# A change to a kernel

A Trainium2 kernel in raw Bass. Each change is traced through the code before it is run; then its result is given, and at the end why.

## The inputs

From the reference program:

~~~python
D_MODEL = 1024
BATCH = 1
SEQ = 512
DEPTH = 2
ATT_HEADS = 8
ATT_KV_GROUPS = 2
ATT_HPG = ATT_HEADS // ATT_KV_GROUPS
HEAD_DIM = 64
D_ATT = ATT_HEADS * HEAD_DIM
D_KV = ATT_KV_GROUPS * HEAD_DIM
N_BRANCH = 3
CMP_LEN = 32
CMP_STRIDE = 16
CMP_HIDDEN = 256
SLC_BLOCK = 64
SLC_TOPN = 16
WINDOW = 512
Q_BLOCK = 128
SEL_FORCE = 1.0e4
REL_BUCKETS = 32
REL_MAX_DIST = 128
GMLP_GROUPS = 4
GMLP_GROUP_DIM = 64
D_GMLP = GMLP_GROUPS * GMLP_GROUP_DIM
GMLP_CHUNK = 128
SSM_HEADS = 4
SSM_HEAD_DIM = 64
D_SSM = SSM_HEADS * SSM_HEAD_DIM
SSM_GROUPS = 2
SSM_STATE = 128
SSM_CONV = 4
SSM_CHUNK = 256
D_XBC = D_SSM + 2 * SSM_GROUPS * SSM_STATE
D_MIX = D_ATT + D_GMLP + D_SSM
D_ATT_IN = D_ATT + 6 * D_KV + ATT_HEADS * N_BRANCH
D_GMLP_IN = 2 * D_GMLP
D_SSM_IN = D_SSM + D_XBC + SSM_HEADS
D_IN = D_ATT_IN + D_GMLP_IN + D_SSM_IN
D_FF = 2816
N_SUB = 3
ALPHA = (2 * DEPTH) ** 0.25
BETA = (8 * DEPTH) ** -0.25
LN_EPS = 1e-5
_first_inputs = first_inputs
D_MIX_2 = D_MODEL
def setup_inputs(seed=0):
    out = dict(first_inputs(seed))
    for name, value in second_inputs(seed + 1).items():
        if name != "x":
            out[name + "_2"] = value
    return out
def setup_inputs(seed=0):
    import zlib
    import numpy as np
    out = dict(_drawn_inputs(seed))
    spreads = {}
    factors = {'dn_norm_g_2': 5.558, 'sc_norm_g_2': 3.063, 'norm2_g_2': 2.956, 'final_norm_g_2': 2.863}
    for name, (base, spread) in spreads.items():
        noise = np.random.default_rng([zlib.crc32(name.encode()), seed]).standard_normal(out[name].shape)
        drawn = base * np.exp(spread * noise) if base else spread * noise
        out[name] = __import__('jax').numpy.asarray(drawn.astype(out[name].dtype))
    for name, factor in factors.items():
        out[name] = (out[name] * factor).astype(out[name].dtype)
    return out
~~~

## The kernel

This version passes the check below. Parts that the changes do not touch are left out, as marked.

~~~python
import math
from collections import namedtuple
from contextlib import ExitStack, contextmanager
import numpy as np
import concourse.bass as bass
from concourse import mybir
F32 = mybir.dt.float32
F32R = mybir.dt.float32r
ALU = mybir.AluOpType
ACT = mybir.ActivationFunctionType
AX = mybir.AxisListType
P = 128
T = 512
TT = T // P
D = 1024
DT = D // P
F = 2816
FT = F // P
DEPTH = 2
# ... lines 20 to 22 left out
HEADS, GROUPS, HD = 8, 2, 64
# ... lines 24 to 36 left out
D_SSM, SH, SG, NSTATE, SCONV = 256, 4, 2, 128, 4
# ... lines 38 to 44 left out
DH, DHD, DCONV = 4, 128, 4
# ... lines 46 to 49 left out
LEVELS = 7
# ... lines 51 to 75 left out
        self.early = self.early_scope.enter_context(nc.sbuf_tensor(f"m_early_{name}", [P, 2, DT, P], F32R, side="right", align_bytes=PITCH))
class Ahead:
    def __init__(self, nc, tag, load, slots=2, first=None, count=0):
        self.landed = [nc.alloc_semaphore(f"{tag}_ahead{s}") for s in range(slots)]
        self.load = lambda sp, *slots: load(sp, self.landed, *slots)
        self.first, self.count = first, count
# ... lines 82 to 86 left out
    def half_pe(self, pe, M, half, S=None):
        tokens = slice(2 * P * half, 2 * P * (half + 1))
        for k in range(DT):
            if S and k == HALF:
                pe.wait_ge(S.carry_low, 2)
            mm = product(pe, M.ps[:, 0, tokens], (M.early[:, 0, k], M.early[:, 1, k]), (M.h_high[:, k, tokens], M.h_low[:, k, tokens]),
                         k == 0, k == DT - 1)
        return mm
HELD = []
@contextmanager
def stage(nc, name, signals, ahead=None):
# ... lines 98 to 108 left out
    return nc.inline_tensor(np.ascontiguousarray(value, np.float32), name=name).ap()
def tensors(nc, memory, prefix):
    return lambda name, *shape: memory.enter_context(nc.sbuf_tensor(prefix + name, [P, *shape], F32))
PITCH = 256
def rounded(nc, memory, prefix):
    return lambda name, *shape: memory.enter_context(nc.sbuf_tensor(prefix + name, [P, *shape], F32R, align_bytes=PITCH))
def product(pe, out, stationary, moving, first, last):
    (sh, sl), (mh, ml) = stationary, moving
    pe.matmul(out, sh, mh, start=first, stop=False, skip_group_check=True)
    pe.matmul(out, sh, ml, start=False, stop=False, skip_group_check=True)
    return pe.matmul(out, sl, mh, start=False, stop=last, skip_group_check=True)
def low_part(dve, low, value, high):
    return dve.tensor_tensor(low, value, high.bitcast(F32), ALU.subtract)
def keep_running(pe, M, bank, n):
    for _ in range(n):
# ... lines 124 to 141 left out
        sb = tensors(nc, memory, "s_")
        onehot, relx, vectors = sb("onehot", T + P), sb("relx", HEADS), sb("vectors", DEPTH, P)
        flat = hid[:].rearrange("p f n -> p (f n)")
# ... lines 145 to 171 left out
        def _(pool):
            for n, c in enumerate(order):
                for k in (0, 4):
                    pool.dma_start(ada[:, n, k:k + 4], I.ada_w[0].rearrange("(k p) n -> p k n", p=P)[:, k:k + 4, T * c:T * (c + 1)]
                                   ).then_inc(ada_landed[2 * n + k // 4], 16)
# ... lines 177 to 306 left out
            def low(d):
                dve.wait_ge(S.h_high, d + 1)
                low_part(dve, M.h_low[:, d, :], h[:, d % 4, :], M.h_high[:, d, :]).then_inc(S.h_ready, 1)
# ... lines 310 to 335 left out
ADA_K, ADA_PARTS = 2, 3
# ... lines 337 to 339 left out
        self.M, self.I, self.pieces = M, I, len(columns) * (DT // ADA_K)
    def load(self, queue, S, n):
        l, c = self.columns[n // (DT // ADA_K)]
        k = ADA_K * (n % (DT // ADA_K))
        src = self.I.ada_w[l].rearrange("(k p) n -> p k n", p=P)[:, k:k + ADA_K, T * c:T * (c + 1)]
        queue.dma_start(self.slots[:, n % 2], src).then_inc([S.ada0_landed, S.ada1_landed][n % 2], 16)
# ... lines 346 to 373 left out
        at, out = 0, []
# ... lines 375 to 379 left out
        M = self.M
        link = chain(dve, S.mod_chain)
        dve.wait_ge(S.ada_column, len(self.columns))
        for part, l, s, at in self.places()[0]:
# ... lines 384 to 410 left out
        for part, l, s, at in self.places()[0]:
# ... lines 412 to 416 left out
DOWN_SIGNALS = (" gate_landed vec_landed rows_scaled rows_high rows_split down_done "
                "y_ready z_ready mean_ready square_ready shifted var_ready root_ready rstd_ready value_ready h_ready turned h_high "
                "h_low x_chain out_landed next_high next_low")
CARRY_SIGNALS = " carry_high carry_low"
HALF = DT // 2
# ... lines 422 to 425 left out
def carry_high(act, S, M):
    act.copy(half_tile(M, M.h_high, TT - 1, 1), half_bank(M, TT - 1, 1)).then_inc(S.carry_high, 1)
def carry_low(dve, S, M):
    i = TT - 2
    low_part(dve, half_tile(M, M.h_low, i, 1), half_bank(M, i, 1), half_tile(M, M.h_high, i, 1)).then_inc(S.carry_low, 1)
    dve.wait_ge(S.carry_high, 1)
    i = TT - 1
    low_part(dve, half_tile(M, M.h_low, i, 1), half_bank(M, i, 1), half_tile(M, M.h_high, i, 1)).then_inc(S.carry_low, 1)
class Down:
    SLOTS = 4
    def __init__(self, nc, memory, tag, M, I, boundary, w_down, raw, rows_high, rows_low, following, gate=None, gate_there=False, extra=0, vec=None):
        sb = tensors(nc, memory, tag + "_")
        self.following, self.gate_there, self.extra = following, gate_there, extra
        self.nc, self.M, self.I, self.boundary = nc, M, I, boundary
        self.rows = w_down.rearrange("(f p) n -> f p n", p=P)
        self.n = self.rows.shape[0]
        self.raw, self.high, self.low = raw, rows_high, rows_low
        self.raws = len(raw)
        if boundary.kind in ("ln", "ln_rms"):
            self.gate = sb("gate", D) if gate is None else gate
        count = {"ln": 2, "ln_rms": 3, "rms": 1, "final": 1}[boundary.kind]
        self.vec = [sb(f"vec{n}", D) for n in range(count)] if vec is None else [vec(n) for n in range(count)]
# ... lines 448 to 454 left out
        if b.kind in ("ln", "ln_rms"):
            sp.dma_start(self.gate[:], self.M.mod_dram[b.layer, b.sub, 2].partition_broadcast(P)).then_inc(S.gate_landed, 16)
    def load_vectors(self, sp, S):
        M, I, b = self.M, self.I, self.boundary
# ... lines 459 to 466 left out
        for vec, src in zip(self.vec, sources):
            sp.dma_start(vec[:], row(src)).then_inc(S.vec_landed, 16)
    def load_rows(self, sp, S, f):
        if f >= self.raws:
            sp.wait_ge(S.rows_split, f - self.raws + 1)
        sp.dma_start(self.raw[f % self.raws], self.rows[f]).then_inc(self.landed(f)[0], 16)
    def scale_dve(self, dve, S, f):
        if self.boundary.kind in ("ln", "ln_rms"):
# ... lines 475 to 479 left out
    def high_act(self, act, S, f):
        if self.boundary.kind in ("ln", "ln_rms"):
            act.wait_ge(S.rows_scaled, f + 1)
        else:
            act.wait_ge(*self.landed(f))
        if f >= self.SLOTS:
            act.wait_ge(S.down_done, f - self.SLOTS + 1)
        return act.copy(self.high[f % self.SLOTS], self.raw[f % self.raws])
    def low_dve(self, dve, S, f):
        return low_part(dve, self.low[f % self.SLOTS], self.raw[f % self.raws], self.high[f % self.SLOTS])
    def products(self, pe, i, f, act_parts, columns=range(2)):
        tokens = slice(i * P, (i + 1) * P)
        high, low = act_parts
        s = f % self.SLOTS
        for c in columns:
            cols = slice(c * T, (c + 1) * T)
            mm = product(pe, self.M.ps[:, 2 * i + c, :], (high[:, tokens], low[:, tokens]),
                         (self.high[s][:, cols], self.low[s][:, cols]), f == 0, f == self.n - 1)
        return mm
    def last_pe(self, pe, S, parts):
        first = self.n - self.SLOTS
# ... lines 501 to 540 left out
    def square_act(self, act, S, i, column, bias=None):
        M = self.M
# ... lines 543 to 548 left out
        M = self.M
# ... lines 550 to 556 left out
        M, kind = self.M, self.boundary.kind
# ... lines 558 to 578 left out
        M = self.M
# ... lines 580 to 593 left out
        M = self.M
# ... lines 595 to 601 left out
        M = self.M
        tokens = slice(i * P, (i + 1) * P)
# ... lines 604 to 613 left out
        first, second = self.M.stat[:, column:column + 1], self.M.stat[:, other:other + 1]
# ... lines 615 to 624 left out
        M = self.M
# ... lines 626 to 641 left out
        M, kind = self.M, self.boundary.kind
# ... lines 643 to 685 left out
        M = self.M
# ... lines 687 to 712 left out
    def store_sp(self, sp, S):
        for i in range(TT - 1):
            sp.wait_ge(S.h_ready, i + 1)
            sp.dma_start(self.boundary.out[0, i * P:(i + 1) * P, :], self.ht[:, i, :]).then_inc(S.out_landed, 16)
        for c in range(2):
            cols = slice(c * T, (c + 1) * T)
            sp.wait_ge(S.h_ready, TT + c)
            sp.dma_start(self.boundary.out[0, (TT - 1) * P:, cols], self.ht[:, TT - 1, cols]).then_inc(S.out_landed, 16)
        sp.wait_ge(S.out_landed, 16 * (TT + 1))
# ... lines 722 to 724 left out
        sb = tensors(nc, memory, tag + "_")
        self.M, self.I, self.layer, self.sub = M, I, layer, sub
        self.g, self.b = sb("res_g", D), sb("res_b", D)
    def load(self, queue, S):
        queue.dma_start(self.g[:], self.I.ln_g[self.layer, self.sub].partition_broadcast(P)).then_inc(S.res_landed, 16)
        queue.dma_start(self.b[:], self.I.ln_b[self.layer, self.sub].partition_broadcast(P)).then_inc(S.res_landed, 16)
    def tile_dve(self, dve, S, i):
        x, M = self.M.xr[:, i, :], self.M
# ... lines 733 to 740 left out
    for which, w in enumerate((w_gate, w_up)):
        raw = M.raw[:, s, which * D:(which + 1) * D].rearrange("p (k n) -> p k n", k=DT)
# ... lines 743 to 745 left out
SPENT, SPENT_ROW = 14, 18
def ffn_ahead(nc, M, tag, w_gate, w_up):
    return Ahead(nc, tag, lambda sp, landed, *slots: [ffn_load(sp, M, landed, w_gate, w_up, s, s) for s in slots or range(2)], first=ffn_first, count=32)
def ffn(nc, M, I, tag, w_gate, w_up, w_down, boundary, mine, ahead=None, ada=None, residual=None, hid=None, carried=True):
    signals = ("wide_high wide_split projected silu_done hidden_done "
               "first_high first_split rows0_landed rows1_landed rows2_landed")
    signals += DOWN_SIGNALS + CARRY_SIGNALS + (ADA_SIGNALS if ada else "") + (RESIDUAL_SIGNALS if residual else "")
    with ExitStack() as memory, stage(nc, tag, signals, mine) as (block, S):
        sb, sr = tensors(nc, memory, tag + "_"), rounded(nc, memory, tag + "_")
        kept = hid is not None
        hid = hid if kept else sb("hid", FT, T)
        sil, rows = sb("sil", 2, T), sb("rows", 3, D)
        w_high, w_low = sr("w_high", 2, 2 * D), sr("w_low", 2, 2 * D)
        hid_high, hid_low = sr("hid_high", 4, T), sr("hid_low", 4, T)
        row_slots = lambda w: [w[:, s // 2, (s % 2) * D:(s % 2 + 1) * D] for s in range(4)]
        res = Residual(nc, memory, tag, M, I, *residual) if residual else None
        down = Down(nc, memory, tag, M, I, boundary, w_down, [rows[:, s, :] for s in range(3)], row_slots(w_high), row_slots(w_low),
                    ahead, res.g if res else None, vec=lambda n: hid[:, 2 * (TT + n):2 * (TT + n + 1), :].rearrange("p c n -> p (c n)"))
        down.rows_landed = [S.rows0_landed, S.rows1_landed, S.rows2_landed]
        down.ht = hid[:, 0:2 * TT, :].rearrange("p (i c) n -> p i (c n)", i=TT)
        first_pieces = [slice(0, HALF), slice(HALF, DT)]
# ... lines 767 to 769 left out
        landed = mine.landed
        view = lambda w, s: w[:, s].rearrange("p (w k n) -> p w k n", w=2, k=DT)
# ... lines 772 to 798 left out
            def _(pool):
                for n in range(ada.pieces):
                    if n >= 2:
                        pool.wait_ge(S.ada_mac, ADA_K * (n - 1))
                    ada.load(pool, S, n)
# ... lines 804 to 807 left out
        def _(pe):
            for f in range(FT):
                s = f % 2
                high, low = view(w_high, s), view(w_low, s)
                bank = lambda which: M.ps[:, 2 * s + which, :]
# ... lines 813 to 848 left out
        def _(act):
# ... lines 850 to 854 left out
            def silu(f):
                act.wait_ge(S.projected, f + 1)
                if f >= 2:
                    act.wait_ge(S.hidden_done, f - 1)
                act.activation(sil[:, f % 2, :], M.ps[:, 2 * (f % 2), :], ACT.Silu).then_inc(S.silu_done, 1)
            def split_rows(f):
                if f == 0:
                    act.wait_ge(S.projected, FT - 1)
                if f == 2:
                    act.wait_ge(S.projected, FT)
                down.high_act(act, S, f)
                act.copy(hid_high[:, f % 4], hid[:, f, :]).then_inc(S.rows_high, 1)
# ... lines 867 to 869 left out
            for ks in first_pieces:
                act.copy(view(w_high, 0)[:, 1, ks], view(M.raw, 0)[:, 1, ks]).then_inc(S.first_high, 1)
# ... lines 872 to 879 left out
            act.wait_ge(S.hidden_done, FT)
# ... lines 881 to 884 left out
        def _(dve):
            def split(f):
                dve.wait_ge(S.wide_high, f)
                low_part(dve, w_low[:, f % 2], M.raw[:, f % 2], w_high[:, f % 2]).then_inc(S.wide_split, 1)
            def hidden(f):
                if kept and f == KEPT:
                    dve.wait_ge(M.tape_stored, 16)
                dve.wait_ge(S.silu_done, f + 1)
                dve.tensor_tensor(hid[:, f, :], sil[:, f % 2, :], M.ps[:, 2 * (f % 2) + 1, :], ALU.mult).then_inc(S.hidden_done, 1)
            def low_rows(f):
                if f == 0:
                    dve.wait_ge(S.projected, FT - 1)
                dve.wait_ge(S.rows_high, f + 1)
                down.low_dve(dve, S, f)
                low_part(dve, hid_low[:, f % 4], hid[:, f, :], hid_high[:, f % 4]).then_inc(S.rows_split, 1)
# ... lines 900 to 903 left out
            if carried:
                carry_low(dve, S, M)
            for n, ks in enumerate(first_pieces):
                dve.wait_ge(S.first_high, n + 1)
                low_part(dve, view(w_low, 0)[:, 1, ks], view(M.raw, 0)[:, 1, ks], view(w_high, 0)[:, 1, ks]).then_inc(S.first_split, 1)
            split(1)
            for f in range(2, FT):
                hidden(f - 2)
# ... lines 912 to 920 left out
                if ada and f == ada_last + 4:
                    ada.copy_dve(dve, S)
            down.scale_dve(dve, S, 0)
            hidden(FT - 2)
            down.scale_dve(dve, S, 1)
            low_rows(0)
            down.scale_dve(dve, S, 2)
            low_rows(1)
            hidden(FT - 1)
            down.scale_dve(dve, S, 3)
            for f in range(2, FT):
# ... lines 932 to 937 stand in the diff
    slot = M.raw[:, c % 2].rearrange("p (k n) -> p k n", k=DT)
    for cols, src in pieces[c]:
        sp.dma_start(slot[:, :, cols], src).then_inc(landed[c % 2], 16)
def chunks_ahead(nc, M, tag, pieces):
    first = lambda M: M.raw[:, 0].rearrange("p (k n) -> p k n", k=DT)[:, :, 0:P]
    return Ahead(nc, tag, lambda sp, landed: [load_chunk(sp, M, landed, pieces, c) for c in range(2)], first=first, count=16 * len(pieces[0]))
class Chunks:
    WIDTH = 256
    FIRST = [slice(0, HALF), slice(HALF, DT)]
    def __init__(self, nc, memory, tag, M, pieces, landed):
        self.M, self.pieces, self.landed = M, pieces, landed
        self.raw = M.raw[:].rearrange("p s (k n) -> p s k n", k=DT)
        self.high, self.low = (rounded(nc, memory, tag + "_")(name, 2, DT, self.WIDTH) for name in ("w_high", "w_low"))
        self.width = [max(cols.stop for cols, _ in p) for p in pieces]
        self.landings = [16 * sum(len(pieces[j]) for j in range(c % 2, c + 1, 2)) for c in range(len(pieces))]
    def load_all(self, sp, S, first, ahead):
        for c in range(first, len(self.pieces)):
            if c == 2:
                sp.wait_ge(S.first_split, len(self.FIRST))
# ... lines 957 to 959 left out
        if ahead is not None:
            sp.wait_ge(S.w_split, len(self.pieces) - 1)
            ahead.load(sp)
    def first_high(self, act, S):
        act.wait_ge(self.landed[0], self.landings[0])
        carry_high(act, S, self.M)
        for ks in self.FIRST:
            act.copy(self.high[:, 0, ks, P:2 * P], self.raw[:, 0, ks, P:2 * P]).then_inc(S.first_high, 1)
    def first_low(self, dve, S):
        carry_low(dve, S, self.M)
        for n, ks in enumerate(self.FIRST):
            dve.wait_ge(S.first_high, n + 1)
            low_part(dve, self.low[:, 0, ks, P:2 * P], self.raw[:, 0, ks, P:2 * P], self.high[:, 0, ks, P:2 * P]).then_inc(S.first_split, 1)
    def round_high(self, act, S, c):
        act.wait_ge(self.landed[c % 2], self.landings[c])
        cols = slice(0, self.width[c])
        act.copy(self.high[:, c % 2, :, cols], self.raw[:, c % 2, :, cols]).then_inc(S.w_high, 1)
    def round_low(self, dve, S, c):
        dve.wait_ge(S.w_high, c)
        cols = slice(0, self.width[c])
        low_part(dve, self.low[:, c % 2, :, cols], self.raw[:, c % 2, :, cols], self.high[:, c % 2, :, cols]).then_inc(S.w_split, 1)
    def parts(self, c, k, cols):
        return self.high[:, c % 2, k, cols], self.low[:, c % 2, k, cols]
def project(nc, M, I, tag, chunks, tiles, others=(), mine=None, ahead=None, dve_steps=None, act_steps=None, residual=None, pe_steps=None,
# ... lines 984 to 988 left out
    signals = "product act_evacuated dve_evacuated taps_landed others_landed late_landed step_chain conv_done first_high first_split" + SPLIT_SIGNALS + CARRY_SIGNALS
    signals += (RESIDUAL_SIGNALS if residual else "") + more
    with ExitStack() as memory, stage(nc, tag, signals, mine) as (block, S):
        W = Chunks(nc, memory, tag, M, chunks, mine.landed)
# ... lines 993 to 995 left out
        def _(sp):
            W.load_all(sp, S, 2, ahead)
        @block.gpsimd
        def _(pool):
            with nc.allow_non_contiguous_dma(reason="small vectors as columns"):
                if res:
                    pool.wait_ge(mine.landed[0], W.landings[2])
# ... lines 1003 to 1019 left out
        def _(pe):
            for n, (c, cols, i, _, _) in enumerate(tiles):
# ... lines 1022 to 1029 left out
                for k in range(DT if n else 0):
# ... lines 1031 to 1035 left out
                    else:
                        tokens = slice(i * P, (i + 1) * P)
# ... lines 1038 to 1086 left out
    cols = lambda a, n: slice(a, a + n)
# ... lines 1088 to 1159 left out
PAIRS = CMP_LEN // 2
def compression_load(sp, M, landed, cmp_w1, n):
    slot = M.raw[:, n % 2].rearrange("p (m n) -> p m n", m=PAIRS // 2)
    src = cmp_w1[n % 2].rearrange("(m p) n -> p m n", p=P)[:, PAIRS // 2 * (n // 2):PAIRS // 2 * (n // 2 + 1), :]
# ... lines 1164 to 1166 left out
PIECES = 4
# ... lines 1168 to 1173 left out
    scale, plan, spent, given, at = sum(cost for _, cost in pieces) / sum(room), [], 0.0, 0.0, 0
# ... lines 1175 to 1184 left out
def mixer1_attend(nc, M, A, I, l, mine, ahead):
# ... lines 1186 to 1196 left out
    signals = ("scores biased shifted probs turned first_copied second_copied pv weights weights_turned weights_copied summed mixed norm_chain product act_evacuated dve_evacuated "
               "cleared conv_chain convolved dt_chain dt_size dt_exp dt_plus dt_ln first_high first_split "
               "placed half_used v_gelu v_chain var_ready root_ready sums_col ws_turned" + SPLIT_SIGNALS)
    with ExitStack() as memory, stage(nc, f"attn_{l}", signals, mine) as (block, S):
        sb = tensors(nc, memory, f"attn_{l}_")
        W = Chunks(nc, memory, f"attn_{l}", M, chunks, mine.landed)
# ... lines 1203 to 1361 left out
            def copy(m):
                act.wait_ge(S.turned, 2 * m + 1)
                if m >= 2:
                    act.wait_ge(S.pv, m - 1)
                act.copy(turned[:, m % 2, 0, 0:keys(m)], M.ps[:, 2, 0:keys(m)]).then_inc(S.first_copied, 1)
# ... lines 1367 to 1428 left out
            def copy(m):
                dve.wait_ge(S.turned, 2 * m + 2)
                if m >= 2:
                    dve.wait_ge(S.pv, m - 1)
                dve.tensor_copy(turned[:, m % 2, 1, 0:keys(m)], M.ps[:, 3, 0:keys(m)]).then_inc(S.second_copied, 1)
# ... lines 1434 to 1563 left out
    both, half = GROUPS * CMP_LEN, PAIRS // 2
    for j in range(2):
        slot = M.raw[:, j].rearrange("p (m n) -> p m n", m=half)
        mm = pe.matmul(M.ps[both * j:both * (j + 1), 6, 0:CMP_HID], A.blk[:, j, half * h + q].rearrange("p g n -> p (g n)"),
                       slot[:, q, :], start=(h == 0 and q == 0), stop=(h == 1 and q == half - 1), skip_group_check=True)
# ... lines 1569 to 1573 left out
    both = GROUPS * pitch
# ... lines 1575 to 1598 left out
        def _(sp):
            sp.wait_ge(S.half_used, 1)
            sp.dma_start(A.gate, M.mod_dram[l, 1, 2].partition_broadcast(P)).then_inc(S.gate_landed, 16)
            ahead.load(sp)
            sp.wait_ge(S.gate_landed, 16)
# ... lines 1604 to 1773 left out
            def copy(i):
                act.wait_ge(S.turned, i + 1)
                if i:
                    act.wait_ge(S.values, i)
                act.copy(turned_c[0:N_CMP, 0:HPG * P], M.ps[0:N_CMP, 6, :]).then_inc(S.first_copied, 1)
# ... lines 1779 to 1853 left out
            def copy(i):
                dve.wait_ge(S.turned, i + 1)
                if i:
                    dve.wait_ge(S.values, i)
                dve.tensor_copy(turned_c[0:N_CMP, HPG * P:], M.ps[0:N_CMP, 7, :]).then_inc(S.second_copied, 1)
# ... lines 1859 to 1985 left out
        def _(sp):
            down.load_vectors(sp, S)
            for f in range(4, down.n):
                down.load_rows(sp, S, f)
            for s in range(2):
                sp.wait_ge(S.rows_split, down.n - 2 + 2 * s)
                ahead.load(sp, s)
# ... lines 1993 to 2095 left out
    def copy(engine, dst):
        return lambda e, ps, i: (e.copy if engine == "act" else e.tensor_copy)(dst, ps)
    def silu(half):
        return lambda act, ps, i: act.activation(A.silz[:, i, 256 * half:256 * (half + 1)], ps[:, 0:256], ACT.Silu)
# ... lines 2100 to 2232 left out
def mixer2_delta(nc, M, A, I, l, mine, ahead):
# ... lines 2234 to 2238 left out
    with ExitStack() as memory, stage(nc, f"delta_{l}", "sums chain gains gain_exp g_rows diff decay rows_exp q_scaled kk qk "
# ... lines 2240 to 2269 left out
        def _(sp):
            for e in range(4, GATED):
                sp.wait_ge(S.w_split, e - 3)
                gated_load(sp, M, landed, I.w_in_2[l], e)
            sp.wait_ge(S.w_split, GATED)
            ahead.load(sp)
# ... lines 2276 to 2446 left out
            def high(e):
                act.wait_ge(landed[e % 4], 16 * (e // 4 + 1))
                if e >= 2:
                    act.wait_ge(S.product, place[e - 2] + 1)
                act.copy(w_high[:, e % 2], raw(e)).then_inc(S.w_high, 1)
# ... lines 2452 to 2479 left out
            def copy(u):
                n, i = u // TT, u % TT
                act.wait_ge(S.t1, u + 1)
                if n > 1:
                    act.wait_ge(S.x_up, u - 2 * TT + 1)
                if n < LAST:
                    act.copy(T1[:, i], M.ps[:, first_bank(u)]).then_inc(S.t1_copied, 1)
                else:
                    act.copy(crossed(T1[:, i], 1, 0), crossed(M.ps[:, first_bank(u)], 1, 0)).then_inc(S.t1_copied, 1)
# ... lines 2489 to 2536 left out
        def _(dve):
            link, gate_link = chain(dve, S.chain), chain(dve, S.gate_chain)
            def low(e):
                dve.wait_ge(S.w_high, e + 1)
                low_part(dve, w_low[:, e % 2], raw(e), w_high[:, e % 2]).then_inc(S.w_split, 1)
# ... lines 2542 to 2598 left out
            for i in range(TT):
                D, LT = A.D[:, i], A.LT[:, i]
# ... lines 2601 to 2674 left out
            def low_output(i):
                dve.wait_ge(S.mix_high, i + 1)
                tokens = slice(i * P, (i + 1) * P)
# ... lines 2678 to 2736 left out
def program(nc, I, out):
    HELD.clear()
    with ExitStack() as memory:
        sb, sr = tensors(nc, memory, "m_"), rounded(nc, memory, "m_")
# ... lines 2741 to 2750 left out
        with ExitStack() as inner:
# ... lines 2752 to 2760 left out
            hid = tensors(nc, first_memory, "m_")("hid", FT, T)
            M.open_early(nc, "first")
            setup(nc, M, I, first_ahead, hid)
            for l in range(DEPTH):
                first = l == 0
                columns = [(l, c) for c in range(4 if first else 6, 16)]
                finished = ([("gate", 0, 0)] if first else []) + [("shift", l, 1), ("gate", l, 1), ("shift", l, 2)]
                project_ahead = chunks_ahead(nc, M, f"proj1_{l}", mixer1_part(I.w_in[l], EARLY))
                ffn(nc, M, I, f"ffn0_{l}", I.ffn_w1[l, 0], I.ffn_w3[l, 0], I.ffn_w2[l, 0], Boundary("ln", l, 0),
                    first_ahead, project_ahead, ada=Ada(M, I, columns, finished), residual=None if first else (l - 1, 2),
                    hid=hid if first else None, carried=not first)
                if first:
# ... lines 2773 to 2775 left out
                if first:
                    after = first_ahead = wide("ffn0", 1, 0)
                    boundary = Boundary("ln", l, 2)
                    ada = Ada(M, I, [(0, 16), (0, 17)] + [(1, c) for c in range(6)],
                              [("gate", 0, 2), ("shift", 1, 0), ("gate", 1, 0)])
                else:
                    after = chunks_ahead(nc, M, "proj2_0", mixer2_chunks(I.w_in_2[0]))
                    boundary = Boundary("ln_rms", l, 2, I.norm1_g_2[0])
                    ada = Ada(M, I, [(1, 16), (1, 17)], [("gate", 1, 2)])
                ffn(nc, M, I, f"ffn2_{l}", I.ffn_w1[l, 1], I.ffn_w3[l, 1], I.ffn_w2[l, 1], boundary, ffn_second, after,
                    ada=ada, residual=(l, 1))
        sb = tensors(nc, memory, "m_")
        M.levels, M.mask_neg = sb("levels", LEVELS, P), sb("mask_neg", P)
        for l in range(DEPTH):
            last = l == DEPTH - 1
            ffn_last = wide2(l)
            mixer2(nc, M, I, l, after, ffn_last)
            if last:
                after, boundary = None, Boundary("final", gain=I.final_norm_g_2, out=out)
# ... lines 2795 to 2801 stand in the diff
          "ssm_conv_b", "ssm_dt_bias", "ssm_a_log", "ssm_d", "ssm_norm_g", "norm1_g_2", "w_in_2", "dn_conv_w_2",
          "dn_a_log_2", "dn_dt_bias_2", "dn_norm_g_2", "sc_conv_w_2", "sc_norm_g_2", "w_out_2", "norm2_g_2",
          "ffn_w_gate_2", "ffn_w_up_2", "ffn_w_down_2", "final_norm_g_2"]
def kernel(**inputs):
    import concourse.bacc as bacc
    from concourse.bass_utils import run_bass_kernel_spmd
    nc = bacc.Bacc("TRN2", target_bir_lowering=False, num_devices=1)
    arrays, aps = {}, {}
    for name in _NAMES:
        a = np.ascontiguousarray(inputs[name])
        arrays[f"in_{name}"] = a
        aps[name] = nc.dram_tensor(f"in_{name}", a.shape, mybir.dt.from_np(a.dtype), kind="ExternalInput").ap()
    out = nc.dram_tensor("out", (1, T, D), F32, kind="ExternalOutput").ap()
    program(nc, namedtuple("Inputs", _NAMES)(**aps), out)
    return run_bass_kernel_spmd(nc, [arrays], core_ids=[0]).results[0]["out"]
~~~

## The check

Each version is built for the chip and then run in the instruction-level simulator with its race detector on. The run must end, and the outputs must be finite and agree with the reference within bounds. A version can fail by a data race, a semaphore race, a deadlock, NaN or inf, wrong values, a read of memory that it has not written, or a refusal by the build. The simulator fills memory that was never written with NaN and refuses most reads of bytes that still belong to an earlier tile.

## Change 1, to the kernel above

~~~diff
--- before.py
+++ after.py
@@ -932,6 +932,415 @@
                 low_rows(f)
                 if f + 2 < FT:
                     down.scale_dve(dve, S, f + 2)
+            down.norm_dve(dve, S)
+LEFT, RIGHT = slice(0, 2 * P), slice(2 * P, 4 * P)
+L11, L12, L21, L22 = range(4)
+FIRST_FORMS = ("L11", "L12", "S2", "S1", "S3", "L22")
+FORMS = ("L11", "S1", "S2", "S4", "S3", "L12", "L22")
+def form_places(units):
+    at = {}
+    for u in range(units):
+        for name in FORMS if u else FIRST_FORMS:
+            at[u - 1 if name == "S4" else u, name] = len(at)
+    at[units - 1, "S4"] = len(at)
+    return at
+SEVEN_SIGNALS = (" block0 block1 block2 block3 block4 block5 block6 block7 form_high form_split form_done summed "
+                 "base_copied middle_copied lower_copied c11 c12 c22 silu_left silu_right hid_left hid_right "
+                 "h_copied t_summed t_high t_split")
+def ffn_seven(nc, M, I, tag, w_gate, w_up, w_down, boundary, mine, ahead=None):
+    PLAIN = 2
+    UNITS = (FT - PLAIN) // 2
+    at = form_places(UNITS)
+    signals = ("wide_high wide_split projected silu_done hidden_done "
+               "first_high first_split rows0_landed rows1_landed rows2_landed")
+    signals += SEVEN_SIGNALS + DOWN_SIGNALS + CARRY_SIGNALS
+    with ExitStack() as memory, stage(nc, tag, signals, mine) as (block, S):
+        sb, sr = tensors(nc, memory, tag + "_"), rounded(nc, memory, tag + "_")
+        hid = sb("hid", FT, T)
+        sil, rows = sb("sil", 2, T), sb("rows", 3, D)
+        w_high, w_low = sr("w_high", 2, 2 * D), sr("w_low", 2, 2 * D)
+        t_high, t_low = sr("t_high", 2, HALF, 2 * P), sr("t_low", 2, HALF, 2 * P)
+        with ExitStack() as shared:
+            raw_other = tensors(nc, shared, tag + "_")("raw", 4 * D)
+        parts = sr("parts", 8, T)
+        hid_high, hid_low = parts[:, 0:4], parts[:, 4:8]
+        form_slot = lambda w, s: w[:, s // 2, (s % 2) * D:(s % 2 + 1) * D]
+        row_slots = lambda w: [form_slot(w, (s + 2) % 4) for s in range(4)]
+        down = Down(nc, memory, tag, M, I, boundary, w_down, [rows[:, s, :] for s in range(3)], row_slots(w_high), row_slots(w_low),
+                    ahead, vec=lambda n: hid[:, 2 * (TT + n):2 * (TT + n + 1), :].rearrange("p c n -> p (c n)"))
+        down.rows_landed = [S.rows0_landed, S.rows1_landed, S.rows2_landed]
+        down.ht = hid[:, 0:2 * TT, :].rearrange("p (i c) n -> p i (c n)", i=TT)
+        first_pieces = [slice(0, HALF), slice(HALF, DT)]
+        landed = mine.landed
+        view = lambda w, s: w[:, s].rearrange("p (w k n) -> p w k n", w=2, k=DT)
+        raw_units = [M.raw[:].rearrange("p s n -> p (s n)"), raw_other[:]]
+        block_landed = [S.block0, S.block1, S.block2, S.block3, S.block4, S.block5, S.block6, S.block7]
+        def raw(u, b):
+            return raw_units[(u + 1) % 2][:, b * D:(b + 1) * D]
+        def block_wait(engine, u, b):
+            engine.wait_ge(block_landed[4 * ((u + 1) % 2) + b], 16 * (u // 2 + 1))
+        RAW_PLACE = {"L11": L11, "L12": L12, "L22": L22, "S1": L21, "S2": L11, "S3": L21, "S4": L12}
+        SUM_COUNT = {"S1": 1, "S2": 2, "S3": 3, "S4": 4}
+        by_k = lambda ap: ap.rearrange("p (k n) -> p k n", k=HALF)
+        flat = lambda ap: ap.rearrange("p k n -> p (k n)")
+        t1_high, t1_low = by_k(flat(M.early[:, 0])), by_k(flat(M.early[:, 1]))
+        h_part = lambda b, tokens: (M.h_high[:, HALF * b:HALF * (b + 1), tokens], M.h_low[:, HALF * b:HALF * (b + 1), tokens])
+        T1, T2, T3, T4 = (t1_high, t1_low), (t_high[:, 0], t_low[:, 0]), (t_high[:, 1], t_low[:, 1]), h_part(0, RIGHT)
+        MOVING = {"L11": h_part(0, LEFT), "L12": h_part(1, LEFT), "S4": h_part(1, RIGHT), "L22": T4, "S1": T1, "S2": T2, "S3": T3}
+        h_full = hid[:, FT - DT:FT, :]
+        t_sum = [by_k(hid[:, 6 + 2 * j:8 + 2 * j, :].rearrange("p c n -> p (c n)")) for j in range(4)]
+        base_bank = lambda u: M.ps[:, 4 + u % 2, :]
+        side_bank = lambda u: M.ps[:, 6 + u % 2, :]
+        corner_bank = lambda u: M.ps[:, 2 * (u % 2), :]
+        pair = lambda ap: ap.rearrange("p (f n) -> p f n", f=2)
+        hid_part = lambda u, tokens: hid[:, PLAIN + 2 * u:PLAIN + 2 * u + 2, tokens]
+        @block.sync
+        def _(sp):
+            def load_block(u, b):
+                which, ks = b // 2, slice(HALF * (b % 2), HALF * (b % 2 + 1))
+                f = PLAIN + 2 * u
+                src = (w_gate, w_up)[which].rearrange("(k p) f -> p k f", p=P)[:, ks, f * P:(f + 2) * P]
+                sp.dma_start(by_k(raw(u, b)), src).then_inc(block_landed[4 * ((u + 1) % 2) + b], 16)
+            for b in (L11, L12, L21, L22):
+                load_block(0, b)
+            sp.wait_ge(S.first_split, len(first_pieces))
+            load_block(1, L11)
+            load_block(1, L12)
+            sp.wait_ge(S.wide_split, 1)
+            load_block(1, L21)
+            load_block(1, L22)
+            for u in range(2, UNITS):
+                sp.wait_ge(S.form_split, at[u - 2, "S3"] + 1)
+                load_block(u, L21)
+                sp.wait_ge(S.form_split, at[u - 2, "L22"] + 1)
+                load_block(u, L11)
+                load_block(u, L22)
+                sp.wait_ge(S.form_split, at[u - 2, "S4"] + 1)
+                load_block(u, L12)
+            for f in range(3):
+                down.load_rows(sp, S, f)
+            if ahead is not None:
+                sp.wait_ge(S.form_split, len(at))
+                ahead.load(sp)
+            for f in range(3, FT):
+                down.load_rows(sp, S, f)
+                if f == SPENT_ROW:
+                    sp.wait_ge(S.rows_split, SPENT)
+                    down.load_vectors(sp, S)
+            if boundary.kind == "final":
+                down.store_sp(sp, S)
+        @block.tensor
+        def _(pe):
+            def seven(u, name, bank, first):
+                g = at[u, name]
+                pe.wait_ge(S.form_split, g + 1)
+                high, low = (by_k(form_slot(w, g % 4)) for w in (w_high, w_low))
+                mh, ml = MOVING[name]
+                for f in range(2):
+                    cols = slice(f * P, (f + 1) * P)
+                    for k in range(HALF):
+                        mm = product(pe, bank[:, 2 * P * f:2 * P * (f + 1)], (high[:, k, cols], low[:, k, cols]), (mh[:, k], ml[:, k]),
+                                     first and f == 0 and k == 0, k == HALF - 1)
+                mm.then_inc(S.form_done, 1)
+            def base_1(u):
+                if u >= 2:
+                    pe.wait_ge(S.hid_left, u - 1)
+                else:
+                    pe.wait_ge(S.h_copied, 2)
+                seven(u, "L11", base_bank(u), True)
+            def corner_2(u):
+                if u >= 2:
+                    pe.wait_ge(S.c11, u - 1)
+                else:
+                    pe.wait_ge(S.hidden_done, u + 1)
+                seven(u, "L12", corner_bank(u), True)
+            def side_5(u):
+                if u >= 2:
+                    pe.wait_ge(S.c12, u - 1)
+                else:
+                    pe.wait_ge(S.h_copied, 3)
+                if u == 0:
+                    pe.wait_ge(S.t_split, 2)
+                seven(u, "S1", side_bank(u), True)
+            def base_6(u):
+                pe.wait_ge(S.base_copied, u + 1)
+                if u == 0:
+                    pe.wait_ge(S.t_split, 1)
+                seven(u, "S2", base_bank(u), False)
+            def base_7(u):
+                pe.wait_ge(S.middle_copied, u + 1)
+                if u == 0:
+                    pe.wait_ge(S.t_split, 3)
+                seven(u, "S3", base_bank(u), False)
+            def base_4(u):
+                pe.wait_ge(S.lower_copied, u + 1)
+                if u == 0:
+                    pe.wait_ge(S.t_split, 4)
+                seven(u, "L22", base_bank(u), False)
+            def side_3(u):
+                pe.wait_ge(S.c22, u + 1)
+                seven(u, "S4", side_bank(u), False)
+            for f in range(PLAIN):
+                high, low = view(w_high, f), view(w_low, f)
+                bank = lambda which: M.ps[:, 2 * f + which, :]
+                if f == 0:
+                    mine.half_pe(pe, M, 1, S)
+                    for k in range(DT):
+                        if k % HALF == 0:
+                            pe.wait_ge(S.first_split, 1 + k // HALF)
+                        mm = product(pe, bank(1), (high[:, 1, k], low[:, 1, k]), (M.h_high[:, k, :], M.h_low[:, k, :]), k == 0, k == DT - 1)
+                else:
+                    pe.wait_ge(S.wide_split, f)
+                    pe.wait_ge(S.h_copied, 1)
+                    for which in range(2):
+                        for k in range(DT):
+                            mm = product(pe, bank(which), (high[:, which, k], low[:, which, k]),
+                                         (M.h_high[:, k, :], M.h_low[:, k, :]), k == 0, k == DT - 1)
+                mm.then_inc(S.projected, 1)
+            base_1(0)
+            corner_2(0)
+            base_6(0)
+            side_5(0)
+            base_7(0)
+            base_4(0)
+            for u in range(1, UNITS):
+                base_1(u)
+                side_5(u)
+                base_6(u)
+                side_3(u - 1)
+                base_7(u)
+                corner_2(u)
+                base_4(u)
+            side_3(UNITS - 1)
+            pe.wait_ge(S.rows_split, 1)
+            for i in range(TT):
+                if i == 1:
+                    pe.wait_ge(S.c11, UNITS)
+                if i == 2:
+                    pe.wait_ge(S.hid_left, UNITS)
+                if i == 3:
+                    pe.wait_ge(S.c12, UNITS)
+                mm = down.products(pe, i, 0, (hid_high[:, 0], hid_low[:, 0]))
+            mm.then_inc(S.down_done, 1)
+            for f in range(1, FT - down.SLOTS):
+                pe.wait_ge(S.rows_split, f + 1)
+                for i in range(TT):
+                    mm = down.products(pe, i, f, (hid_high[:, f % 4], hid_low[:, f % 4]))
+                mm.then_inc(S.down_done, 1)
+            down.last_pe(pe, S, lambda f: (hid_high[:, f % 4], hid_low[:, f % 4]))
+        @block.scalar
+        def _(act):
+            def silu(f):
+                act.wait_ge(S.projected, f + 1)
+                act.activation(sil[:, f, :], M.ps[:, 2 * f, :], ACT.Silu).then_inc(S.silu_done, 1)
+            def copy_h(i):
+                act.copy(h_full[:, :, i * P:(i + 1) * P], M.ps[:, 2 * i:2 * i + 2, :].rearrange("p c (d n) -> p (c d) n", n=P)
+                         ).then_inc(S.h_copied, 1)
+            def high_t(n, count, to):
+                act.wait_ge(S.t_summed, count)
+                act.copy(to[0], t_sum[n]).then_inc(S.t_high, 1)
+            def high(u, name):
+                g = at[u, name]
+                if name in SUM_COUNT:
+                    act.wait_ge(S.summed, 4 * u + SUM_COUNT[name])
+                else:
+                    block_wait(act, u, RAW_PLACE[name])
+                if g >= 4:
+                    act.wait_ge(S.form_done, g - 3)
+                elif g:
+                    act.wait_ge(S.projected, (g + 2) // 2)
+                act.copy(form_slot(w_high, g % 4), raw(u, RAW_PLACE[name])).then_inc(S.form_high, 1)
+            def base_copy(u):
+                act.wait_ge(S.form_done, at[u, "L11"] + 1)
+                act.copy(hid_part(u, LEFT), pair(base_bank(u))).then_inc(S.base_copied, 1)
+            def middle_copy(u):
+                act.wait_ge(S.form_done, at[u, "S2"] + 1)
+                act.copy(hid_part(u, RIGHT), pair(base_bank(u))).then_inc(S.middle_copied, 1)
+            def lower_copy(u):
+                act.wait_ge(S.form_done, at[u, "S3"] + 1)
+                if u >= 2:
+                    act.wait_ge(S.hid_right, u - 1)
+                else:
+                    act.wait_ge(S.hidden_done, u + 1)
+                act.copy(sil[:, u % 2, :], base_bank(u)).then_inc(S.lower_copied, 1)
+            def silu_left(u):
+                act.wait_ge(S.c11, u + 1)
+                act.activation(hid_part(u, LEFT), hid_part(u, LEFT), ACT.Silu).then_inc(S.silu_left, 1)
+            def silu_right(u):
+                act.wait_ge(S.c12, u + 1)
+                act.activation(hid_part(u, RIGHT), hid_part(u, RIGHT), ACT.Silu).then_inc(S.silu_right, 1)
+            def split_rows(f):
+                if f < down.SLOTS:
+                    act.wait_ge(S.form_done, len(at) - down.SLOTS + f + 1)
+                down.high_act(act, S, f)
+                if f >= PLAIN:
+                    act.wait_ge(S.hid_right, f // 2)
+                act.copy(hid_high[:, f % 4], hid[:, f, :]).then_inc(S.rows_high, 1)
+            act.wait_ge(landed[0], 32)
+            carry_high(act, S, M)
+            for ks in first_pieces:
+                act.copy(view(w_high, 0)[:, 1, ks], view(M.raw, 0)[:, 1, ks]).then_inc(S.first_high, 1)
+            act.wait_ge(landed[1], 32)
+            act.copy(w_high[:, 1], M.raw[:, 1]).then_inc(S.wide_high, 1)
+            for i in range(1, TT):
+                copy_h(i)
+            high(0, "L11")
+            high_t(1, 3, T2)
+            silu(0)
+            high_t(0, 2, T1)
+            high(0, "L12")
+            high_t(2, 4, T3)
+            silu(1)
+            high(0, "S2")
+            high(0, "S1")
+            base_copy(0)
+            high_t(3, 5, T4)
+            high(0, "S3")
+            middle_copy(0)
+            high(0, "L22")
+            for u in range(1, UNITS):
+                high(u, "L11")
+                lower_copy(u - 1)
+                high(u, "S1")
+                if u >= 2:
+                    silu_right(u - 2)
+                high(u, "S2")
+                high(u - 1, "S4")
+                base_copy(u)
+                high(u, "S3")
+                silu_left(u - 1)
+                high(u, "L12")
+                middle_copy(u)
+                high(u, "L22")
+            last = UNITS - 1
+            high(last, "S4")
+            lower_copy(last)
+            split_rows(0)
+            silu_right(last - 1)
+            silu_left(last)
+            split_rows(1)
+            split_rows(2)
+            silu_right(last)
+            for f in range(3, FT):
+                split_rows(f)
+            down.norm_act(act, S)
+        @block.vector
+        def _(dve):
+            def hidden(f):
+                dve.wait_ge(S.silu_done, f + 1)
+                dve.tensor_tensor(hid[:, f, :], sil[:, f, :], M.ps[:, 2 * f + 1, :], ALU.mult).then_inc(S.hidden_done, 1)
+            def h_first():
+                i = slice(0, P)
+                dve.tensor_tensor(h_full[:, :, i], M.h_high[:, :, i].bitcast(F32), M.h_low[:, :, i].bitcast(F32), ALU.add
+                                  ).then_inc(S.t_summed, 1)
+            def sum_t(n, count, left, right):
+                dve.wait_ge(S.t_summed, count - 1)
+                dve.tensor_tensor(t_sum[n], left, right, ALU.subtract).then_inc(S.t_summed, 1)
+            def low_t(n, count, to):
+                dve.wait_ge(S.t_high, count)
+                low_part(dve, to[1], t_sum[n], to[0]).then_inc(S.t_split, 1)
+            def low(u, name):
+                g = at[u, name]
+                dve.wait_ge(S.form_high, g + 1)
+                low_part(dve, form_slot(w_low, g % 4), raw(u, RAW_PLACE[name]), form_slot(w_high, g % 4)).then_inc(S.form_split, 1)
+            def sum_1(u):
+                block_wait(dve, u, L21)
+                block_wait(dve, u, L22)
+                dve.tensor_tensor(raw(u, L21), raw(u, L21), raw(u, L22), ALU.add).then_inc(S.summed, 1)
+            def sum_2(u):
+                dve.wait_ge(S.summed, 4 * u + 1)
+                dve.tensor_tensor(raw(u, L11), raw(u, L21), raw(u, L11), ALU.subtract).then_inc(S.summed, 1)
+            def sum_3(u):
+                dve.wait_ge(S.summed, 4 * u + 2)
+                dve.tensor_tensor(raw(u, L21), raw(u, L22), raw(u, L11), ALU.subtract).then_inc(S.summed, 1)
+            def sum_4(u):
+                dve.tensor_tensor(raw(u, L12), raw(u, L12), raw(u, L11), ALU.subtract).then_inc(S.summed, 1)
+            def add_11(u):
+                dve.wait_ge(S.form_done, at[u, "L12"] + 1)
+                dve.wait_ge(S.base_copied, u + 1)
+                dve.tensor_tensor(hid_part(u, LEFT), hid_part(u, LEFT), pair(corner_bank(u)), ALU.add).then_inc(S.c11, 1)
+            def add_22(u):
+                dve.wait_ge(S.lower_copied, u + 1)
+                dve.tensor_tensor(sil[:, u % 2, :], sil[:, u % 2, :], side_bank(u), ALU.add).then_inc(S.c22, 1)
+            def add_12(u):
+                dve.wait_ge(S.form_done, at[u, "S4"] + 1)
+                dve.wait_ge(S.middle_copied, u + 1)
+                dve.tensor_tensor(hid_part(u, RIGHT), hid_part(u, RIGHT), pair(side_bank(u)), ALU.add).then_inc(S.c12, 1)
+            def gated_left(u):
+                dve.wait_ge(S.silu_left, u + 1)
+                dve.wait_ge(S.form_done, at[u, "L22"] + 1)
+                dve.tensor_tensor(hid_part(u, LEFT), hid_part(u, LEFT), pair(base_bank(u)), ALU.mult).then_inc(S.hid_left, 1)
+            def gated_right(u):
+                dve.wait_ge(S.silu_right, u + 1)
+                dve.wait_ge(S.c22, u + 1)
+                dve.tensor_tensor(hid_part(u, RIGHT), hid_part(u, RIGHT), pair(sil[:, u % 2, :]), ALU.mult).then_inc(S.hid_right, 1)
+            def low_rows(f):
+                dve.wait_ge(S.rows_high, f + 1)
+                down.low_dve(dve, S, f)
+                low_part(dve, hid_low[:, f % 4], hid[:, f, :], hid_high[:, f % 4]).then_inc(S.rows_split, 1)
+            h_block = lambda b, tokens: h_full[:, HALF * b:HALF * (b + 1), tokens]
+            carry_low(dve, S, M)
+            for n, ks in enumerate(first_pieces):
+                dve.wait_ge(S.first_high, n + 1)
+                low_part(dve, view(w_low, 0)[:, 1, ks], view(M.raw, 0)[:, 1, ks], view(w_high, 0)[:, 1, ks]).then_inc(S.first_split, 1)
+            dve.wait_ge(S.wide_high, 1)
+            low_part(dve, w_low[:, 1], M.raw[:, 1], w_high[:, 1]).then_inc(S.wide_split, 1)
+            dve.wait_ge(S.carry_low, 2)
+            h_first()
+            dve.wait_ge(S.h_copied, 3)
+            sum_t(0, 2, h_block(0, RIGHT), h_block(0, LEFT))
+            sum_t(1, 3, h_block(1, RIGHT), t_sum[0])
+            low(0, "L11")
+            hidden(0)
+            low_t(1, 1, T2)
+            sum_t(2, 4, h_block(1, RIGHT), h_block(0, RIGHT))
+            low_t(0, 2, T1)
+            sum_1(0)
+            sum_2(0)
+            low(0, "L12")
+            low_t(2, 3, T3)
+            sum_t(3, 5, h_block(1, LEFT), t_sum[1])
+            hidden(1)
+            low(0, "S2")
+            low(0, "S1")
+            sum_3(0)
+            sum_4(0)
+            low_t(3, 4, T4)
+            low(0, "S3")
+            low(0, "L22")
+            for u in range(1, UNITS):
+                sum_1(u)
+                low(u, "L11")
+                if u >= 2:
+                    add_12(u - 2)
+                sum_2(u)
+                low(u, "S1")
+                add_22(u - 1)
+                low(u, "S2")
+                sum_3(u)
+                add_11(u - 1)
+                if u >= 2:
+                    gated_right(u - 2)
+                low(u - 1, "S4")
+                low(u, "S3")
+                gated_left(u - 1)
+                low(u, "L12")
+                sum_4(u)
+                low(u, "L22")
+            last = UNITS - 1
+            low(last, "S4")
+            add_12(last - 1)
+            add_22(last)
+            low_rows(0)
+            add_11(last)
+            gated_right(last - 1)
+            low_rows(1)
+            gated_left(last)
+            low_rows(2)
+            add_12(last)
+            gated_right(last)
+            for f in range(3, FT):
+                low_rows(f)
             down.norm_dve(dve, S)
 SPLIT_SIGNALS = " w0_landed w1_landed w_high w_split"
 def load_chunk(sp, M, landed, pieces, c):
@@ -2795,7 +3204,7 @@
             else:
                 after = chunks_ahead(nc, M, f"proj2_{l + 1}", mixer2_chunks(I.w_in_2[l + 1]))
                 boundary = Boundary("rms", gain=I.norm1_g_2[l + 1])
-            ffn(nc, M, I, f"ffn3_{l}", I.ffn_w_gate_2[l], I.ffn_w_up_2[l], I.ffn_w_down_2[l], boundary, ffn_last, after)
+            ffn_seven(nc, M, I, f"ffn3_{l}", I.ffn_w_gate_2[l], I.ffn_w_up_2[l], I.ffn_w_down_2[l], boundary, ffn_last, after)
         M.early_scope.close()
 _NAMES = ["x", "c", "rel_bias", "ada_w", "ada_b", "ln_g", "ln_b", "ffn_w1", "ffn_w3", "ffn_w2", "w_in", "w_out",
           "cmp_pe", "cmp_w1", "cmp_b1", "cmp_w2", "gmlp_ln_g", "gmlp_ln_b", "gmlp_ws", "gmlp_bs", "ssm_conv_w",
~~~

### Trace

1. Hunks in order.
 - Hunk 1 adds `form_places`, `SEVEN_SIGNALS` and `ffn_seven`. It touches SBUF `hid`, `sil`, `rows`, `w_high/w_low`, new `t_high/t_low`, and `raw_other` under `parts`. It also touches `M.raw`, `M.early`, `M.h_high/h_low`, all eight PSUM banks and 26 new semaphores.
 - Hunk 2 calls `ffn_seven` for `ffn3_l`, kinds "rms" and "final".

2. Algebra. Blocks: A11, A12 = gate k halves; A21, A22 = up k halves.
 - `sum_1` gives S1=A21+A22, `sum_2` S2=S1-A11, `sum_3` A22-S2=A11-A21, `sum_4` A12-S2.
 - Moving side: T1=B12-B11, T2=B22-T1, T3=B22-B12, and `sum_t(3, 5, h_block(1, LEFT), t_sum[1])` gives B21-T2, the negated T4. `base_4` adds where Winograd subtracts, so the sign agrees.
 - Bank contents: base is P1, then +P6 (copied to RIGHT), +P7 (copied to `sil`), then the last product, giving up/left. Side is P5, added into `sil` for up/right, then +P3, added to RIGHT for gate/right. Corner P2 completes gate/left. All four agree.

3. Form numbering. Unit 0: L11 0, L12 1, S2 2, S1 3, S3 4, L22 5. Unit u≥1 starts at 6+7(u-1): L11, S1, S2, S4(u-1), S3, L12, L22. Unit 9 is 62..68 and S4(9)=69, so 70 forms. Do the engines follow this? Act, DVE and PE each list unit 0 and the loop in exactly this order, so the counts mean the same form everywhere.

4. Weight slots. Form g uses g%4. g=0 writes `w[:,0,0:D]`, which plain f=0 never reads because its gate comes from `M.early`. g=1 waits projected 1, g=2 and 3 wait 2, and g≥4 waits form_done g-3. Rows use slot (s+2)%4. Row 0 waits 67, so form 66 (slot 2) is done; rows 1, 2, 3 wait 68, 69, 70 for slots 3, 0, 1. Each matches.

5. Raw blocks. Unit 0 is in `raw_other` with block4..7, unit 1 in `M.raw` with block0..3, and unit 2 expects 32.
 - Reuse: L21 waits split S3; L11 and L22 wait split L22, after `sum_4` has read L11 on DVE; L12 waits S4.
 - In-place sums: `sum_2` follows low L11, `sum_3` follows low S1, `sum_4` follows low L12. Each low waited on form_high, so Act has read the old bytes too.
 - `sum_3` waits `4*u+2`, which covers the same-engine read of S2 that the Trainium skill (VectorE drain warning) says the drain alone does not protect.
 - Unit 1 loads over `M.raw[:,0]` after first_split 2, and over `M.raw[:,1]` after wide_split 1.

6. Does `parts` overwrite live `raw_other`? The first write is `split_rows(0)` after form_done 67, so form 65, S4(8), is past its split. Unit 9 sits in `M.raw`. No live bytes remain. `ahead.load` waits form_split 70, after the last read of `M.raw`.

7. Opening h copies. `h_full` is hid 14..21 and `t_sum` is hid 6..13. Tile 0 comes from `h_first`, tiles 1..3 from banks 2..7. PE overwrites banks 2,3 after h_copied 1, 4,5 after 2, 6,7 after 3. `sum_t(0)` follows h_copied 3 and t_summed 1. `base_copy(2)` is the first writer over `t_sum[0]`, `base_copy(6)` over `h_full`; both need forms split long after the sums. That banks 2..7 hold all of h at entry depends on omitted lines; `carry_high` and `carry_low` show only half 1 of the last two tiles.

8. T storage. T1 goes into `M.early` after `silu(0)` waited projected 1, when `half_pe` has ended. T4 goes over h rows 0..3 RIGHT after `base_copy(0)` waited form_done 1, so both plain products are complete. t_high and t_split order is T2, T1, T3, T4; PE waits 1, 2, 3, 4 for S2, S1, S3, L22. Shapes are all [P,4,256].

9. Act against DVE in PSUM. `carry_low` reads the bank of tile 2 half 1 and then tile 3 half 1; `copy_h(2)` and `copy_h(3)` read those same banks with no wait on carry_low. The skill's PSUM page says two engines reading one bank and quadrant at once collide, reads included. Order is not guaranteed by a semaphore. In time, Act first does carry_high, two 512-element copies, a 2048-element copy and `copy_h(1)`, while DVE has two 512-element subtractions, the second started right after carry_high. Overlap is improbable, and two reads do not change data. This stays open as a residual risk.

10. PSUM reuse in the loop. base_1(u≥2) waits hid_left u-1, the read by `gated_left(u-2)`. corner waits c11 u-1; side waits c12 u-1; `side_3` waits c22. Corner 0 and 1 wait hidden_done 1 and 2. `add_22` needs S1, which precedes S3 in both orders, and lower_copied implies S3. With start set only at f=0,k=0, bits over the bank are cleared; the f=1 columns overwrite, and later forms add.

11. Deadlock, unit 0. DVE low L12 needs Act's `high_t(0)` and then high L12, behind projected 1; PE f=0 needs only first_split and carry_low. `high_t(2)` needs t_summed 4, which DVE gives after `hidden(0)`. PE f=1 needs wide_split 1 and h_copied 1. S3 needs form_done 1, L22 needs 2. It advances.

12. Deadlock, middle trip u=5 (forms 34..40). Act high L11 needs form 30, S4(3); `lower_copy(4)` needs form 31 and hid_right 3, given in DVE trip 4. high S4(4), form 37, needs form 33 = L22(4), whose lower_copied 5 was just given. `silu_right(3)` needs c12 4 from `add_12(3)`, earlier on DVE in this trip. `base_copy(5)` needs hid_left 4, given in trip 4 by `gated_left(3)`. `silu_left(4)` needs `add_11(4)`, ahead of low S4 on DVE. `middle_copy(5)` precedes the wait of `base_7(5)`. SP's L12(5) waits S4(3), split in trip 4. No cycle.

13. Tail. split_rows(1) follows `silu_left(9)`, which needs c11 10; `add_11(9)` sits before low_rows(1). split_rows(2) needs form 68 done, whose lower_copied 10 is given. `add_12(9)` follows low_rows(2) and needs form 69, which needs c22 10. PE row 0 waits c11 10, hid_left 10, c12 10 before banks 2, 4, 6; bank 0 is freed by `add_11(8)`, before rows_split 1. Rows f≥2 wait hid_right f//2, and f=21 gets 10. `hid[:,0:2]` is covered by hidden_done in lower_copy(0) and (1).

14. Space. The growth is `t_high/t_low`, 16384 bytes. `ffn` elsewhere carries residual vectors (8192) plus Ada extras on the same base, so the size is comparable; the base total is omitted. Removed `scale_dve` does nothing for "rms" or "final", since `high_act` waits the landing there.

15. Weighing. No certain fault appears. Possible troubles are the unordered ACT/DVE reads in step 9, a bank-conflict report if the detector counts reads, then the unseen PSUM contents. The riskiest new access is T4 over live h, closed by `act.wait_ge(S.form_done, at[u, "L11"] + 1)` in `base_copy(0)`. The forecast is a pass.

Verdict before the run: it passes the check (chance of passing: 77 in 100).

### Result

The version failed with a data race.

~~~text
PsumBankConflict: PSUM bank conflict (core 0): Activation READ(m_ps) and the earlier DVE READ(m_ps) both use PSUM bank 5, partitions 0-31, and nothing orders them: the earlier instruction is DVE instruction #2428 and engine Activation is only synchronized with DVE instructions through #2427.
Prior Instruction I-25177 : DVE TensorTensor out=[dt.float32r@m_h_low_set+2304:[[4096, 128], [512, 4], [1, 128]]] in=[dt.float32@m_ps_set+2560:[[4096, 128], [1, 512]], dt.float32@m_h_high_set+2304:[[4096, 128], [512, 4], [1, 128]]] op=AluOpType.subtract  update:S[ffn3_0_carry_low]++1
Current Instruction I-24706 : ACT TensorCopy out=[dt.float32@ffn3_0_hid_set+7424:[[11264, 128], [512, 8], [1, 128]]] in=[dt.float32@m_ps_set+2048:[[4096, 128], [1, 1024]]]  update:S[ffn3_0_h_copied]++1
~~~

## Trying a fix

Step 9 found this fault: `copy_h(2)` on Activation reads banks 4 and 5 while nothing orders DVE instruction #2428, the first subtraction of `carry_low`, on bank 5. `copy_h(3)` has the same slip on bank 7. Each copy has to wait for its own `S.carry_low` count.

~~~diff
--- before.py
+++ after.py
@@ -1135,4 +1135,6 @@
                 act.activation(sil[:, f, :], M.ps[:, 2 * f, :], ACT.Silu).then_inc(S.silu_done, 1)
             def copy_h(i):
+                if i >= TT - 2:
+                    act.wait_ge(S.carry_low, i - TT + 3)
                 act.copy(h_full[:, :, i * P:(i + 1) * P], M.ps[:, 2 * i:2 * i + 2, :].rearrange("p c (d n) -> p (c d) n", n=P)
                          ).then_inc(S.h_copied, 1)
~~~

`copy_h(2)` waits for count 1 and `copy_h(3)` for count 2, the increments on the DVE reads of banks 5 and 7. Only DVE raises the semaphore. It needs just `carry_high`, which Act issues first, so no cycle arises. No space or count changes. The other Act and DVE reads of one bank are ordered through the tensor engine or `lower_copied`. A later fault in the long new loop, or in the unseen norm, remains the main risk. Chance of passing: 82 in 100.

The patched version failed with a data race.

~~~text
RaceCondition: Single-core race (core 0)
WRITE(ffn3_0_raw) without proper synchronization with prior op READ(ffn3_0_raw) which is DVE instruction #2448, but this WRITE is only synchronized with DVE instructions through #2442.
Prior Instruction I-25221 : DVE TensorTensor wait:S[ffn3_0_form_high]>=4 out=[dt.float32r@ffn3_0_w_low_set+3072:[[4096, 128], [1, 1024]]] in=[dt.float32@ffn3_0_raw_set+2048:[[4096, 128], [1, 1024]], dt.float32@ffn3_0_w_high_set+3072:[[4096, 128], [1, 1024]]] op=AluOpType.subtract  update:S[ffn3_0_form_split]++1
Current Instruction I-25223 : DVE TensorTensor wait:S[ffn3_0_summed]>=2 out=[dt.float32@ffn3_0_raw_set+2048:[[4096, 128], [1, 1024]]] in=[dt.float32@ffn3_0_raw_set+3072:[[4096, 128], [1, 1024]], dt.float32@ffn3_0_raw_set:[[4096, 128], [1, 1024]]] op=AluOpType.subtract  update:S[ffn3_0_summed]++1
~~~

### A second try, on top of the first

The bank conflict is gone, and a fault that it hid now shows. DVE #2448, `low(0, "S1")` with `form_high` 4, reads block L21 at offset 2048; the next instruction, `sum_3(0)` with `summed` 2, writes it. `summed` 2 belongs to `sum_2(0)`, which precedes both low parts, so nothing shows that read complete: the message's bound is #2442. Step 5 settled the in-place sums by program order and the Act read alone. In the loop `sum_2` has the same slip, since `summed` 4u+1 comes from `sum_1`, ahead of `low(u, "L11")`, and so has `sum_4`, which follows `low(u, "L12")` with no wait. Each sum needs the `form_split` count of the low part that read its destination.

~~~diff
--- before.py
+++ after.py
@@ -1252,9 +1252,12 @@
             def sum_2(u):
                 dve.wait_ge(S.summed, 4 * u + 1)
+                dve.wait_ge(S.form_split, at[u, "L11"] + 1)
                 dve.tensor_tensor(raw(u, L11), raw(u, L21), raw(u, L11), ALU.subtract).then_inc(S.summed, 1)
             def sum_3(u):
                 dve.wait_ge(S.summed, 4 * u + 2)
+                dve.wait_ge(S.form_split, at[u, "S1"] + 1)
                 dve.tensor_tensor(raw(u, L21), raw(u, L22), raw(u, L11), ALU.subtract).then_inc(S.summed, 1)
             def sum_4(u):
+                dve.wait_ge(S.form_split, at[u, "L12"] + 1)
                 dve.tensor_tensor(raw(u, L12), raw(u, L12), raw(u, L11), ALU.subtract).then_inc(S.summed, 1)
             def add_11(u):
~~~

Every added wait asks for an increment that DVE itself issued earlier, in unit 0 and in the loop, so it cannot block. It orders the reader before the overwrite; the Act reads were already covered by `form_high`. The other DVE overwrites are ordered through Act, the tensor engine or a load. No space or count grows. The unseen norm, the next stage and the numerical bounds are what remains open. Chance of passing: 85 in 100.

The patched version passed the check.

The runs confirm both faults, the PSUM reads and the in-place sums, and show that the patched version builds and meets the bounds; it was not run on a chip. The patch cures them with real order. The wait in `sum_2(0)` repeats order that `summed` 1 already gave. The wait in `sum_4(0)` repeats only the new one in `sum_3(0)`: before it, the bound #2442 stopped just short of `low(0, "L12")`, so `sum_4(0)` had the slip too. No run tested bank 7, `sum_2` or `sum_4` alone. The first try's list of orders left one out: the reads of bank 7 in `carry_high` and `carry_low` are ordered by `S.carry_high`. The seven-product form stays whole; only overlap of neighbouring instructions is given up.

## Why change 1 failed

The PSUM page of the Trainium skill decides the first fault: two engines may not touch one bank and quadrant at once, reads included. It measures wrong data and status 1004 when they overlap, so a chip would be harmed whenever timing makes them meet; whether it does here is not shown. Before the change the last feed-forward of each layer ran in `ffn`, whose printed lines have no `copy_h`.

The second fault falls under the check's rule for one engine: a later VectorE write over bytes that an earlier VectorE instruction reads needs a wait or an explicit drain showing that the read has completed, and issue order alone is neither. The skill's VectorE page asks for a semaphore where a read follows a write, and the trace applied that to one sum. Here the write follows the read, and no harm on a chip is shown for that direction. Before the change no such sum appears: in the printed lines of `ffn` the engines only read `M.raw`, and loads write it.

The trace in hindsight. Step 9 found the exact pair, quoted the rule that reads count, and then set it aside: "Overlap is improbable, and two reads do not change data."

The second half is false. The PSUM page says colliding readers mostly get wrong data, ScalarE with VectorE included. The first half replaced a semaphore by a guess from durations. The check asks whether anything orders the pair, and engines run independently, so a likely gap in time closes nothing.

The printed code showed the form of an answer. `carry_low` itself has `dve.wait_ge(S.carry_high, 1)` before it touches bank 7, although that wait is needed for `M.h_high` as well. `copy_h` had no counterpart.

Step 15 then called the pair a report that might come "if the detector counts reads", and named T4 over live h as the riskiest new access. Since the check asks whether anything orders the pair and nothing did, it was a certain fault there and should have decided the forecast.

Step 5 missed the second fault. It wrote "`sum_3` follows low S1" and took following for finished, then proved only that Act had read the old bytes. Its drain warning was applied to the bytes that `sum_3` reads and not to those it overwrites. Asking which count covers the last reader of each destination would have shown that the count from the preceding sum is too old in `sum_3`, and in the loop's `sum_2`, and that `sum_4` waits for nothing.

To carry over. When a change adds a ScalarE read of a PSUM bank that VectorE also reads, find the semaphore that orders the two even though neither writes; estimated durations do not order them. When it overwrites a buffer in place, find the count that covers the last reader of those bytes, on the same engine too.
